# A change to a kernel

A Trainium2 kernel in Tile. Each change is traced through the code before it is run; then its result is given, and at the end why.

## The inputs

From the reference program:

~~~python
D_MODEL = 2048
BATCH = 1
SEQ = 256
DEPTH = 1
N_SUB = 3
D_FF = 5632
POOL_WINDOWS = (2, 4, 8, 16)
POOL_GROUPS = len(POOL_WINDOWS)
POOL_GROUP_W = D_MODEL // 8
POOL_W = POOL_GROUPS * POOL_GROUP_W
HEAD_DIM = 64
N_HEADS = 16
N_KV_HEADS = 2
GQA_GROUP = N_HEADS // N_KV_HEADS
WINDOW = 128
BLK = 128
NUM_BUCKETS = 32
MAX_EXACT = NUM_BUCKETS // 2
REL_MAX_DIST = 128
EPS = 1e-6
NEG_INF = -1e30
IN_SPLITS = (POOL_W, N_HEADS * HEAD_DIM, N_KV_HEADS * HEAD_DIM, N_KV_HEADS * HEAD_DIM, D_MODEL, D_MODEL)
IN_W = sum(IN_SPLITS)
kernel_name = "hybrid_pool_swa_gated_macaron_block"
_drawn_inputs = setup_inputs
def setup_inputs(seed: int = 0) -> dict:
    key = jax.random.key(seed)
    ks = jax.random.split(key, 24)
    L = DEPTH
    def dense(k, shape, fan_in):
        return jax.random.normal(k, shape, jnp.float32) * (fan_in ** -0.5)
    def gain(k, shape, s=0.05):
        return 1.0 + s * jax.random.normal(k, shape, jnp.float32)
    return {
        "x": jax.random.normal(ks[0], (BATCH, SEQ, D_MODEL), jnp.float32),
        "c": jax.random.normal(ks[1], (BATCH, D_MODEL), jnp.float32),
        "w_ada": dense(ks[2], (L, D_MODEL, 3 * N_SUB * D_MODEL), D_MODEL),
        "b_ada": 0.02 * jax.random.normal(ks[3], (L, 3 * N_SUB * D_MODEL), jnp.float32),
        "g_ffn1": gain(ks[4], (L, D_MODEL)),
        "w_ffn1_gu": dense(ks[5], (L, D_MODEL, 2 * D_FF), D_MODEL),
        "w_ffn1_down": dense(ks[6], (L, D_FF, D_MODEL), D_FF),
        "g_mix": gain(ks[7], (L, D_MODEL)),
        "w_in": dense(ks[8], (L, D_MODEL, IN_W), D_MODEL),
        "pool_mix": dense(ks[9], (L, POOL_GROUPS, POOL_GROUP_W, POOL_GROUP_W), POOL_GROUP_W),
        "pool_scale": gain(ks[10], (L, POOL_W), 0.1),
        "w_pool_up": dense(ks[11], (L, POOL_W, D_MODEL), POOL_W),
        "q_gain": gain(ks[12], (L, HEAD_DIM)),
        "k_gain": gain(ks[13], (L, HEAD_DIM)),
        "sinks": jax.random.normal(ks[14], (L, N_HEADS), jnp.float32),
        "rel_bias": 0.5 * jax.random.normal(ks[15], (NUM_BUCKETS, N_HEADS), jnp.float32),
        "w_attn_up": dense(ks[16], (L, N_HEADS * HEAD_DIM, D_MODEL), N_HEADS * HEAD_DIM),
        "w_o": dense(ks[17], (L, D_MODEL, D_MODEL), D_MODEL),
        "g_ffn2": gain(ks[18], (L, D_MODEL)),
        "w_ffn2_gu": dense(ks[19], (L, D_MODEL, 2 * D_FF), D_MODEL),
        "w_ffn2_down": dense(ks[20], (L, D_FF, D_MODEL), D_FF),
    }
def setup_inputs(seed=0):
    import zlib
    import numpy as np
    out = dict(_drawn_inputs(seed))
    spreads = {}
    factors = {'g_ffn1': 2.735,
     'g_mix': 3.112,
     'q_gain': 8.0,
     'k_gain': 8.0,
     'sinks': 21.376,
     'g_ffn2': 3.079}
    for name, (base, spread) in spreads.items():
        noise = np.random.default_rng([zlib.crc32(name.encode()), seed]).standard_normal(out[name].shape)
        drawn = base * np.exp(spread * noise) if base else spread * noise
        out[name] = __import__('jax').numpy.asarray(drawn.astype(out[name].dtype))
    for name, factor in factors.items():
        out[name] = (out[name] * factor).astype(out[name].dtype)
    return out
~~~

## The kernel

This version passes the check below. Parts that the changes do not touch are left out, as marked.

~~~python
from contextlib import ExitStack
import concourse.bass as bass
import concourse.tile as tile
from concourse import mybir
from concourse._compat import with_exitstack
from concourse.masks import make_identity
F32 = mybir.dt.float32
F32R = mybir.dt.float32r
BF16 = mybir.dt.bfloat16
AF = mybir.ActivationFunctionType
ALU = mybir.AluOpType
AX = mybir.AxisListType
P = 128
D = 2048
S = 256
T = S // P
DFF = 5632
KD = D // P
KF = DFF // P
NH, NKV, HD = 16, 2, 64
POOL_WINDOWS = (2, 4, 8, 16)
PW = 1024
GW = 256
EPS = 1e-6
NEG = -1e30
CW = 512
# ... lines 27 to 37 stand in the diff
                pool_mix, pool_scale, w_pool_up, q_gain, k_gain, sinks, rel_bias, w_attn_up,
                w_o, g_ffn2, w_ffn2_gu, w_ffn2_down, pool_w, onehot, out):
    nc = tc.nc
    pool = lambda name, bufs=1, **kw: ctx.enter_context(tc.tile_pool(name=name, bufs=bufs, **kw))
    const = pool("const")
    sb = pool("sb")
    ps = pool("ps", space=bass.MemoryType.PSUM)
    dram = pool("dram", space=bass.MemoryType.DRAM)
    uid = [0]
    def nm(s):
        uid[0] += 1
        return f"{s}_{uid[0]}"
    def t_(shape, tag, bufs=1, dt=F32):
        return sb.tile(list(shape), dt, tag=tag, bufs=bufs, name=nm(tag))
    cur, rr = [0], [0]
    def bank_at(i, shape):
        return ps.tile(list(shape), F32, tag=f"bank{i}", name=nm("bank"))
    def bank(shape=(P, CW)):
        rr[0] = (rr[0] + 1) % 4
        return bank_at((1 - cur[0]) * 4 + rr[0], shape)
    ident = const.tile([P, P], F32, name="ident")
    make_identity(nc, ident)
    ones_f = const.tile([P, P], F32, name="ones_f")
# ... lines 61 to 73 stand in the diff
        w = a.shape[1]
        hi = t_([P, w], "t2", T2, F32R)
        lo = t_([P, w], "t2", T2, F32R)
        nc.scalar.copy(hi, a)
        nc.vector.tensor_tensor(lo, a, hi.bitcast(F32), ALU.subtract)
# ... lines 79 to 85 stand in the diff
        m = mcol[:, j, k:k + n]
        nc.vector.tensor_reduce(m, d, AX.X, ALU.add)
        i, o = j // 3, j % 3
        bc = bcol[:, (2 * i + o) * KD + k:(2 * i + o) * KD + k + n]
        if o == 0:
            nc.vector.tensor_tensor(m, m, bc, ALU.add)
        else:
            nc.vector.scalar_tensor_tensor(out=m, in0=m, scalar=1.0, in1=bc, op0=ALU.add, op1=ALU.add)
            nc.vector.tensor_tensor(m, m, gcol[:, i * KD + k:i * KD + k + n], ALU.mult)
    def ada_item(j, c0, i, a):
        if i == 0:
            a.append(t_([P, SW], "acc", 2))
            if j % 3 == 2:
                nc.gpsimd.memset(a[0], 0.0)
                nc.sync.dma_start(a[0][0:1, :], b_ada[0:1, j * D + c0:j * D + c0 + SW])
        raw = t_([P, 2, SW], "raw", RAW)
        nc.sync.dma_start(raw, ada_v[:, 2 * i:2 * i + 2, j * D + c0:j * D + c0 + SW])
        for k in range(2):
            sc = cs[:, 2 * i + k:2 * i + k + 1]
            if i == k == 0 and j % 3 != 2:
                nc.vector.tensor_scalar_mul(a[0], raw[:, k, :], sc)
            else:
                nc.vector.scalar_tensor_tensor(out=a[0], in0=raw[:, k, :], scalar=sc, in1=a[0],
                                               op0=ALU.mult, op1=ALU.add)
        if i < 7:
# ... lines 111 to 130 stand in the diff
    class Set:
        def __init__(self, w, nk, cols, stat, flip=True):
            self.w, self.nk, self.stat = w, nk, stat
            c0, cw = self.cols = cols
            self.chunks = [(o, min(CW, cw - o)) for o in range(0, cw, CW)]
            if flip:
                cur[0] = 1 - cur[0]
            self.banks = [[bank_at(cur[0] * 4 + 2 * t + i, (P, w)) for i, (_, w) in enumerate(self.chunks)]
                          for t in range(T)]
        def load(self, k0, n):
            c0, cw = self.cols
# ... lines 142 to 148 stand in the diff
                wh, wl = wx[:, 0, :], wx[:, 1, :]
            else:
# ... lines 151 to 157 stand in the diff
            first, last = k == k0, k == (self.nk if k1 is None else k1) - 1
            sl = slice(t * P, (t + 1) * P)
            ch = [(i, slice(*self.chunks[i])) for i in range(len(self.chunks))]
            ch = [(i, slice(o.start, o.start + o.stop)) for i, o in ch if chunks is None or i in chunks]
            for i, o in ch:
                nc.tensor.matmul(self.banks[t][i], hi[:, sl], wh[:, o], start=first, stop=False)
            for i, o in ch:
                nc.tensor.matmul(self.banks[t][i], lo[:, sl], wh[:, o], start=False, stop=False)
            for i, o in ch:
                nc.tensor.matmul(self.banks[t][i], hi[:, sl], wl[:, o], start=False, stop=last)
        def step(self, k, raw_k, k0=0, k1=None):
            item = self.prep(k, raw_k)
            for t in range(T):
                self.mm(item, t, None, k0, k1)
    def run(s, hooks=None, k0=0, k1=None):
        grp = min(2 * SW // s.cols[1], 4)
        k1 = s.nk if k1 is None else k1
        for ka in range(k0, k1, grp):
            n = min(grp, k1 - ka)
            raw = s.load(ka, n)
            for k in range(n):
                s.step(ka + k, raw[:, k, :])
                if hooks and (ka + k) in hooks:
                    hooks[ka + k]()
            sidec[0] += sidec[1]
            while side and sidec[0] >= 1:
                sidec[0] -= 1
                side.pop(0)()
        return s.banks
    def pair_T(src, f0, dst_fn):
        b = bank()
        for f in range(2):
            for t in range(T):
                nc.tensor.transpose(b[:, (2 * f + t) * P:(2 * f + t + 1) * P], src(t, f0 + f), ident)
        dst_fn(f0, b)
    ssq = const.tile([P, T, 5], F32, name="ssq")
    nc.gpsimd.memset(ssq, 2 * EPS)
    st = const.tile([P, 8, T], F32, name="st")
    def sumsq(t, n):
        junk = t_([P, CW], "junk", 1, BF16)
        nc.scalar.activation(junk, x_sb[:, t, n * CW:(n + 1) * CW], AF.Square, scale=(D / 2) ** -0.5,
                             accum_out=ssq[:, t, n:n + 1])
    def rsqrt2(v2, s0, r0, a):
        nc.scalar.activation(s0, v2, AF.Sqrt, scale=0.5)
        nc.vector.reciprocal(r0, s0)
        if v2.shape[1] == 1:
            nc.vector.scalar_tensor_tensor(out=a, in0=v2, scalar=r0, in1=r0, op0=ALU.mult, op1=ALU.mult)
        else:
            nc.vector.tensor_tensor(a, r0, r0, ALU.mult)
            nc.vector.tensor_tensor(a, a, v2, ALU.mult)
        nc.vector.tensor_scalar(a, a, -0.25, 1.5, ALU.mult, ALU.add)
    def rstd(t):
        v2, s0, r0, a = (st[:, i, t:t + 1] for i in range(4))
        nc.vector.tensor_reduce(v2, ssq[:, t, :], AX.X, ALU.add)
        rsqrt2(v2, s0, r0, a)
    def scaled(n, t):
        xn = t_([P, CW], "t2", T2)
        nc.vector.tensor_scalar(xn, x_sb[:, t, n * CW:(n + 1) * CW], st[:, 2, t:t + 1], st[:, 3, t:t + 1],
                                ALU.mult, ALU.mult)
        return xn
    def h_T(xn):
        b = bank()
# ... lines 220 to 228 stand in the diff
            if fine:
                nc.vector.tensor_scalar(h[:, f, :], src, g_, b_, ALU.mult, ALU.add)
                nc.scalar.copy(hh[d(k, 1)], h[:, f:f + 1, :])
                nc.vector.tensor_tensor(hl[d(k, 1)], h[:, f:f + 1, :], hh[d(k, 1)].bitcast(F32), ALU.subtract)
            else:
                nc.scalar.activation(h[:, f, :], src, AF.Identity, scale=g_, bias=b_)
        if not fine:
            e = d(4 * n, 4)
            nc.scalar.copy(hh[e], h)
            nc.vector.tensor_tensor(hl[e], h, hh[e].bitcast(F32), ALU.subtract)
    def h_tok(n, t, jb, hh, hl):
# ... lines 240 to 264 stand in the diff
                nc.vector.tensor_tensor(x_sb[:, t, cs_], x_sb[:, t, cs_], y, ALU.add)
                after(t, (c0 + i * CW) // CW)
    def sqrt_table():
        nc.scalar.activation(st[:, 6, 0:1], ssq[:, 1, 1:2], AF.Sqrt)
    def tail(s, c0, jgate, after):
        items = []
# ... lines 271 to 292 stand in the diff
        n = nxt(lambda k: (hh[:, k, :], hl[:, k, :]))
        items = []
# ... lines 295 to 310 stand in the diff
        run(n, {5: ht(2), 9: ht(3)}, TAIL)
        return n.banks, hh, hl
    def store_T(src, f0, n, actT):
        def dst(f, b):
            k = f0 // P + f
            nc.scalar.copy(actT[:, k:k + 2, :].rearrange("p a b -> p (a b)"), b)
        return [lambda f=f: pair_T(lambda t, f: src[:, t, f * P:(f + 1) * P], f, dst) for f in range(0, n // P, 2)]
    def silu_to(sg, g):
        for t in range(T):
            for i in range(len(g[0])):
                nc.scalar.activation(sg[:, t, i * CW:(i + 1) * CW], g[t][i], AF.Silu)
    def times(sg, u):
        for t in range(T):
            for i in range(len(u[0])):
                a = sg[:, t, i * CW:(i + 1) * CW]
                nc.vector.tensor_tensor(a, u[t][i], a, ALU.mult)
    def hook(fs):
        return {3: lambda: [f() for f in fs]} if fs else None
    def ffn(w_gu, w_down, hh, hl, actT, f0, pend, sg, g, jgate, after):
        stat = lambda k: (hh[:, k, :], hl[:, k, :])
        while f0 < DFF:
            fw = min(SW, DFF - f0)
            if sg is None:
                if g is None:
                    g = run(Set(w_gu, KD, (f0, fw), stat), hook(pend))
                    pend = []
                sg = t_([P, T, fw], "sg", 1)
                silu_to(sg, g)
                g = None
            times(sg, run(Set(w_gu, KD, (DFF + f0, fw), stat), hook(pend)))
# ... lines 341 to 385 stand in the diff
    bcol = const.tile([P, KB], F32, name="bcol")
    grow = t_([KG, P], "t2", T2)
    for i, g in enumerate((g_ffn1, g_mix, g_ffn2, pool_scale)):
        n = g.shape[1] // P
        nc.sync.dma_start(grow[i * KD:i * KD + n, :], g[0].rearrange("(k p) -> k p", p=P))
    brow = t_([KB, P], "t2", T2)
    for i in range(3):
        nc.sync.dma_start(brow[2 * KD * i:2 * KD * (i + 1), :],
                          b_ada[0, 3 * i * D:(3 * i + 2) * D].rearrange("(k p) -> k p", p=P))
    for col, row in ((gcol, grow), (bcol, brow)):
        n = row.shape[0]
        b = bank((P, n))
        nc.tensor.transpose(b, row, ident[:n, :n])
        nc.vector.tensor_copy(col, b)
    psc = gcol[:, 3 * KD:]
    for t in range(T):
# ... lines 402 to 407 stand in the diff
    part = [actT[:, a:a + 8, :].rearrange("p a b -> p (a b)").rearrange("p (t n) -> p t n", t=T)
# ... lines 409 to 428 stand in the diff
                        h_tok(n + 1, t, 0, hh, hl)
            for t in range(T):
                for c_ in range(2):
                    a = part[i][:, t, c_ * CW:(c_ + 1) * CW]
                    b = s.banks[t][c_]
                    if n == 0:
                        nc.scalar.copy(a, b)
                    else:
                        nc.vector.tensor_tensor(a, b, a, ALU.add)
                    if n == 3 and i % 2 == 0:
                        nc.scalar.activation(a, a, AF.Silu)
                    if n == 3 and i % 2 == 1:
# ... lines 441 to 447 stand in the diff
    rel = const.tile([NB + 1, NH], F32, name="rel")
    nc.gpsimd.memset(rel[NB:NB + 1, :], NEG)
    nc.sync.dma_start(rel[0:NB, :], rel_bias)
    oh = t_([NB + 1, TOE], "t2", T2)
    nc.sync.dma_start(oh, onehot)
    toe = dram.tile([NH, TOE], F32, name="toe")
    def toeplitz():
        bt = bank((P, TOE))
        nc.tensor.matmul(bt[:NH, :], rel, oh, start=True, stop=True)
        rt = t_([NH, TOE], "t2", T2)
        nc.vector.tensor_copy(rt, bt[:NH, :])
        nc.sync.dma_start(toe, rt)
    toeplitz()
    sink = const.tile([P, NH], F32, name="sink")
    nc.sync.dma_start(sink, sinks[0:1, :].to_broadcast([P, NH]))
    gq = const.tile([P, 2], F32, name="gq")
    for hf in range(2):
        nc.sync.dma_start(gq[hf * HD:(hf + 1) * HD, 0:1], q_gain[0].rearrange("(p o) -> p o", o=1))
        nc.sync.dma_start(gq[hf * HD:(hf + 1) * HD, 1:2], k_gain[0].rearrange("(p o) -> p o", o=1))
    nc.vector.tensor_scalar_mul(gq[:, 0:1], gq[:, 0:1], HD ** -0.5)
    flip = const.tile([P, P], F32, name="flip")
    nc.gpsimd.memset(flip, 0.0)
    nc.gpsimd.affine_select(out=flip, in_=flip, compare_op=ALU.not_equal, fill=1.0, base=-(P - 1),
                            pattern=[[1, P]], channel_multiplier=1)
    def carve(o, *shape):
        n = 1
        for s_ in shape:
            n *= s_
        assert o + n <= KF * S
        a = big[:, o:o + n]
        if len(shape) == 2:
            return a.rearrange("p (a b) -> p a b", b=shape[1])
        return a.rearrange("p (a b c) -> p a b c", b=shape[1], c=shape[2])
    def evac(banks, dst):
        for t in range(T):
            for i, b in enumerate(banks[t]):
                w = b.shape[1]
                nc.scalar.copy(dst[:, t, i * CW:i * CW + w], b)
    b, hh, hl = transition(s, SW, 2, 3, lambda stat: Set(WI, KD, (QO, PW), stat, flip=False))
    big = t_([P, KF * S], "big", 1)
    q_sb = carve(0, T, PW)
    mixT = carve(0, 8, S)
    attnT = carve(2048, 8, S)
    u_sb = carve(4096, T, PW)
    kv_sb = carve(6144, T, 256)
    qT = carve(6656, 8, S)
    kT = carve(8704, NKV, S)
    vR = carve(9216, T, P)
    lg = carve(9472, 4, TOE)
    poolw = carve(9472, 4, TOE)
# ... lines 498 to 504 stand in the diff
    qs = const.tile([P, 6, T, NQK], F32, name="qs")
    def qk_norm():
        for t in range(T):
            for o, src, h0, nh in ((0, q_sb, 0, 8), (CW, q_sb, 8, 8), (0, kv_sb, NH, NKV)):
                w = nh * HD
                sq = t_([P, w], "t2", T2)
                nc.vector.tensor_tensor(sq, src[:, t, o:o + w], src[:, t, o:o + w], ALU.mult)
                nc.vector.tensor_reduce(qs[:, 0, t, h0:h0 + nh], sq.rearrange("p (h d) -> p h d", d=HD), AX.X, ALU.add)
        nc.vector.tensor_scalar(qs[:, 1], qs[:, 0], 2.0 / HD, 2 * EPS, ALU.mult, ALU.add)
        rsqrt2(qs[:, 1], qs[:, 2], qs[:, 3], qs[:, 4])
        nc.vector.tensor_tensor(qs[:, 5], qs[:, 3], qs[:, 4], ALU.mult)
        for t in range(T):
            q3 = q_sb[:, t, :].rearrange("p (h d) -> p h d", d=HD)
            nc.vector.tensor_tensor(q3, q3, qs[:, 5, t, 0:NH].unsqueeze(2).to_broadcast([P, NH, HD]), ALU.mult)
            k3 = kv_sb[:, t, 0:P].rearrange("p (h d) -> p h d", d=HD)
            nc.vector.tensor_tensor(k3, k3, qs[:, 5, t, NH:NQK].unsqueeze(2).to_broadcast([P, NKV, HD]), ALU.mult)
        for a in range(0, 8, 2):
            def dst(f0, b):
                nc.scalar.activation(qT[:, f0:f0 + 2, :].rearrange("p a b -> p (a b)"), b, AF.Copy, scale=gq[:, 0:1])
            pair_T(lambda t, f: q_sb[:, t, f * P:(f + 1) * P], a, dst)
        b = bank()
# ... lines 526 to 532 stand in the diff
        nc.scalar.activation(kT.rearrange("p a b -> p (a b)"), b, AF.Copy, scale=gq[:, 1:2])
        b = bank((P, S))
        for t in range(T):
            nc.tensor.matmul(b[:, t * P:(t + 1) * P], flip, kv_sb[:, t, P:2 * P], start=True, stop=True)
        nc.scalar.copy(vR.rearrange("p a b -> p (a b)"), b)
    HB = 4
# ... lines 539 to 555 stand in the diff
            nc.vector.tensor_tensor(m[:, blk, :], m[:, blk, :], sink[:, h0:h0 + HB], ALU.max)
            nc.vector.tensor_tensor(es[:, blk, :], sink[:, h0:h0 + HB], m[:, blk, :], ALU.subtract)
        nc.vector.tensor_scalar_mul(ng, m, -1.0)
        nc.scalar.activation(es, es, AF.Exp)
        for i in range(HB):
            for blk, (a, e) in enumerate(((0, S), (S, TOE))):
                nc.scalar.activation(l[:, i, a:e], l[:, i, a:e], AF.Exp, bias=ng[:, blk, i:i + 1],
                                     accum_out=sm[:, blk, i:i + 1])
        nc.vector.tensor_tensor(dn, sm, es, ALU.add)
        nc.vector.reciprocal(rc, dn)
        for i in range(HB):
            for blk, (a, e) in enumerate(((0, S), (S, TOE))):
                nc.vector.tensor_scalar_mul(l[:, i, a:e], l[:, i, a:e], rc[:, blk, i:i + 1])
    def heads_out(h0):
        l, kv = lg, h0 // 8
        pT = t_([P, 3, HB, P], "sg", 1)
        for i in range(HB):
            b = bank((P, TOE))
            for g in range(3):
                nc.tensor.transpose(b[:, g * P:(g + 1) * P], l[:, i, g * P:(g + 1) * P], ident)
            nc.scalar.copy(pT[:, :, i, :], b.rearrange("p (g q) -> p g q", g=3))
        b1 = bank((P, 2, P))
        b0 = bank((P, 2, P))
        for hf in range(2):
            r = slice(hf * HD, (hf + 1) * HD)
            vs = slice(kv * HD, (kv + 1) * HD)
            nc.tensor.matmul(b1[r], vR[:, 1, vs], pT[:, 0, hf::2, :], start=True, stop=False)
            nc.tensor.matmul(b1[r], vR[:, 0, vs], pT[:, 1, hf::2, :], start=False, stop=True)
            nc.tensor.matmul(b0[r], vR[:, 0, vs], pT[:, 2, hf::2, :], start=True, stop=True)
        a = h0 // 2
        nc.vector.tensor_copy(attnT[:, a:a + 2, P:2 * P], b1)
        nc.vector.tensor_copy(attnT[:, a:a + 2, 0:P], b0)
    def pooling():
        pT_ = t_([P, 8, S], "sg", 1)
        for a in range(0, 8, 2):
            b = bank((P, 2, S))
            g = a // 2
            for f in range(2):
                lhs = lambda t: u_sb[:, t, (a + f) * P:(a + f + 1) * P]
                nc.tensor.matmul(b[:, f, :], lhs(0), poolw[:, g, 0:S], start=True, stop=False)
                nc.tensor.matmul(b[:, f, P:S], lhs(1), poolw[:, g, S:TOE], start=False, stop=True)
            nc.vector.tensor_copy(pT_[:, a:a + 2, :], b)
        pm = t_([P, 8, GW], "raw", RAW)
        nc.sync.dma_start(pm, pool_mix[0].rearrange("g (k p) d -> p (g k) d", p=P))
        for g in range(4):
            for dd in range(2):
                b = bank((P, S))
                for k in range(2):
                    nc.tensor.matmul(b, pm[:, 2 * g + k, dd * P:(dd + 1) * P], pT_[:, 2 * g + k, :],
                                     start=k == 0, stop=k == 1)
                a = 2 * g + dd
                nc.scalar.activation(mixT[:, a, :], b, AF.Copy, scale=psc[:, a:a + 1])
    evac(run(Set(WI, KD, (UO, PW), hstat), {6: qk_norm}), u_sb)
    def sig(banks, s):
        for t in range(T):
            for i in range(2):
                nc.scalar.activation(s[:, t, i * CW:(i + 1) * CW], banks[t][i], AF.Sigmoid)
        return s
    H = lambda f, h0: (lambda: f(h0))
    hk = {1: pooling, 3: H(heads, 0), 9: lambda: (heads_out(0), heads(4)), 15: H(heads_out, 4)}
    hk2 = {1: H(heads, 8), 7: lambda: (heads_out(8), heads(12)), 13: H(heads_out, 12)}
# ... lines 617 to 629 stand in the diff
                nc.vector.tensor_tensor(a, ya[t][i], a, ALU.mult)
                nc.vector.tensor_tensor(a, a, sa[:, t, i * CW:(i + 1) * CW], ALU.add)
        def tr(sgb=sgb, half_=half_):
            def dst(f, b):
                k = half_ * 8 + f
                nc.scalar.copy(mT[:, k:k + 2, :].rearrange("p a b -> p (a b)"), b)
# ... lines 636 to 651 stand in the diff
        pass
_INS = ['x', 'c', 'w_ada', 'b_ada', 'g_ffn1', 'w_ffn1_gu', 'w_ffn1_down', 'g_mix', 'w_in', 'pool_mix',
        'pool_scale', 'w_pool_up', 'q_gain', 'k_gain', 'sinks', 'rel_bias', 'w_attn_up', 'w_o',
        'g_ffn2', 'w_ffn2_gu', 'w_ffn2_down']
_OUTS = [((1, S, D), 'float32')]
def _shape_constants():
    import numpy as np
    pw = np.zeros((4, P, TOE), np.float32)
    for g, w in enumerate(POOL_WINDOWS):
        full = np.zeros((S, S), np.float64)
        for t in range(S):
            lo = max(t + 1 - w, 0)
            full[lo:t + 1, t] = 1.0 / min(t + 1, w)
            full[t, t] -= 1.0
        pw[g, :, 0:S] = full[0:P]
        pw[g, :, S:] = full[P:, P:]
    n = np.arange(TOE) - (P - 1)
    nf = np.maximum(n, 1).astype(np.float32)
    ex = NB // 2
    large = ex + (np.log(nf / ex) / np.log(128 / ex) * (NB - ex)).astype(np.int32)
    bucket = np.where(n < ex, n, np.minimum(large, NB - 1))
    oh = np.zeros((NB + 1, TOE), np.float32)
    for a in range(TOE):
        oh[bucket[a] if 0 <= n[a] < 128 else NB, a] = 1.0
    return pw, oh
def kernel(**inputs):
    import numpy as _np
    import concourse.bacc as _bacc
    import concourse.tile as _tile
    from concourse import mybir as _mybir
# ... lines 682 to 684 left out
    for name in _INS:
        a = _np.ascontiguousarray(inputs[name])
        arrays[f"in_{name}_dram"] = a
        args.append(nc.dram_tensor(f"in_{name}_dram", a.shape, _mybir.dt.from_np(a.dtype), kind="ExternalInput").ap())
    for name, a in zip(("pool_w", "onehot"), _shape_constants()):
        arrays[f"const_{name}_dram"] = a
        args.append(nc.dram_tensor(f"const_{name}_dram", a.shape, _mybir.dt.from_np(a.dtype), kind="ExternalInput").ap())
    for i, (shape, dtype) in enumerate(_OUTS):
        dt = _mybir.dt.from_np(_np.dtype(dtype))
        args.append(nc.dram_tensor(f"out_{i}_dram", shape, dt, kind="ExternalOutput").ap())
# ... lines 695 to 698 left out
~~~

## The check

Each version is built for the chip and then run in the instruction-level simulator with its race detector on. The run must end, and the outputs must be finite and agree with the reference within bounds. A version can fail by a data race, a semaphore race, a deadlock, NaN or inf, wrong values, a read of memory that it has not written, or a refusal by the build. The simulator fills memory that was never written with NaN and refuses most reads of bytes that still belong to an earlier tile. Tile gives a tile its slot at its first write; tiles of one tag take their slots in the order in which the code first writes them, while other ready work may be reordered; a deadlock over slots is found when the kernel is built.

## Change 1, to the kernel above

~~~diff
--- before.py
+++ after.py
@@ -27,11 +27,9 @@
 SW = 1024
 NB = 32
 TOE = 384
-RAW = 5
-T2 = 4
+RAW = 6
+T2 = 3
 TAIL = 4
-KPE = 8
-XAT = 4
 NS = 6
 @with_exitstack
 def trunk_layer(ctx, tc, x, c, w_ada, b_ada, g_ffn1, w_ffn1_gu, w_ffn1_down, g_mix, w_in,
@@ -61,13 +59,13 @@
     nc.gpsimd.memset(ones_f, 1.0)
     ones = const.tile([P, P], F32R, name="ones")
     nc.vector.tensor_copy(ones, ones_f)
-    half = const.tile([P, P], F32R, name="half")
-    nc.vector.tensor_scalar_mul(half, ones_f, 0.5)
-    c_sb = const.tile([P, KD], F32, name="c_sb")
-    nc.sync.dma_start(c_sb, c[0].rearrange("(p k) -> p k", p=P))
+    c_row = t_([KD, P], "t2", T2)
+    nc.sync.dma_start(c_row, c[0].rearrange("(k p) -> k p", p=P))
+    cb = bank((P, KD))
+    nc.tensor.transpose(cb, c_row, ident[:KD, :KD])
     cs = const.tile([P, KD], F32, name="cs")
-    nc.scalar.activation(cs, c_sb, AF.Silu)
-    ada_v = w_ada[0].rearrange("(p k) n -> p k n", p=P)
+    nc.scalar.activation(cs, cb, AF.Silu)
+    ada_v = w_ada[0].rearrange("(k p) n -> p k n", p=P)
     mcol = const.tile([P, 9, KD], F32, name="mcol")
     gates = {}
     def acc_sum(b, a, lhs):
@@ -79,7 +77,7 @@
         nc.tensor.matmul(b, lhs, hi, start=True, stop=False)
         nc.tensor.matmul(b, lhs, lo, start=False, stop=True)
     def mod_col(j, b, c0):
-        k, n = c0 // P, CW // P
+        k, n = c0 // P, b.shape[1] // P
         d = t_([P, n, P], "t2", T2)
         nc.vector.tensor_tensor(d, b.rearrange("p (a q) -> p a q", a=n),
                                 ident.unsqueeze(1).to_broadcast([P, n, P]), ALU.mult)
@@ -111,20 +109,19 @@
             return
         for o in range(0, SW, CW):
             b = bank()
-            acc_sum(b, a[0][:, o:o + CW], half if j in (2, 8) else ones)
+            acc_sum(b, a[0][:, o:o + CW], ones)
             if j % 3 == 2:
                 if j not in gates:
                     gates[j] = t_([P, D], "gate", 1)
-                nc.scalar.copy(gates[j][:, c0 + o:c0 + o + CW], b)
+                nc.scalar.activation(gates[j][:, c0 + o:c0 + o + CW], b, AF.Copy, scale=1.0 if j == 5 else 0.5)
             else:
                 mod_col(j, b, c0 + o)
     side, sidec = [], [0, 0]
     def ada_side(js, rate):
         sidec[:] = [0, rate]
-        for j in js:
-            for c0 in range(0, D, SW):
-                a = []
-                side.extend(lambda j=j, c0=c0, i=i, a=a: ada_item(j, c0, i, a) for i in range(8))
+        for j, c0 in js:
+            a = []
+            side.extend(lambda j=j, c0=c0, i=i, a=a: ada_item(j, c0, i, a) for i in range(8))
     def flush():
         while side:
             side.pop(0)()
@@ -142,7 +139,7 @@
             raw = t_([P, n, cw], "raw", RAW)
             nc.sync.dma_start(raw, self.w[k0 * P:(k0 + n) * P, c0:c0 + cw].rearrange("(k p) n -> p k n", p=P))
             return raw
-        def prep(self, k, raw_k, extra=False):
+        def prep(self, k, raw_k, extra=False, fine=False):
             c0, cw = self.cols
             if extra:
                 wx = t_([P, 2, cw], "sg", 1, F32R)
@@ -151,7 +148,10 @@
                 wh = t_([P, cw], "wh", 3, F32R)
                 wl = t_([P, cw], "wl", 3, F32R)
             nc.scalar.copy(wh, raw_k)
-            nc.vector.tensor_tensor(wl, raw_k, wh.bitcast(F32), ALU.subtract)
+            step = CW if fine else cw
+            for o in range(0, cw, step):
+                e = slice(o, o + step)
+                nc.vector.tensor_tensor(wl[:, e], raw_k[:, e], wh[:, e].bitcast(F32), ALU.subtract)
             return k, wh, wl, self.stat(k)
         def mm(self, item, t, chunks=None, k0=0, k1=None):
             k, wh, wl, (hi, lo) = item
@@ -220,9 +220,9 @@
         for f in range(4):
             nc.tensor.transpose(b[:, f * P:(f + 1) * P], xn[:, f * P:(f + 1) * P], ident)
         return b
-    def h_mod(b, n, t, jb, hh, hl, fine=False):
+    def h_mod(b, n, t, jb, hh, hl, fine=False, fs=range(4)):
         h = t_([P, 4, P], "t2", T2)
-        ks = [(f, 4 * n + f) for f in range(4)]
+        ks = [(f, 4 * n + f) for f in fs]
         d = lambda k, w: (slice(None), slice(k, k + w), slice(t * P, (t + 1) * P))
         for f, k in ks:
             g_, b_, src = mcol[:, jb + 1, k:k + 1], mcol[:, jb, k:k + 1], b[:, f * P:(f + 1) * P]
@@ -240,25 +240,28 @@
         h_mod(h_T(scaled(n, t)), n, t, jb, hh, hl)
     def new_h():
         return t_([P, KD, S], "hh", 1, F32R), t_([P, KD, S], "hl", 1, F32R)
-    def split_stat(src, alloc):
+    def split_stat(src, kept=None):
         cache = {}
+        def halves(hi, lo, k, n):
+            nc.scalar.copy(hi, src[:, k:k + n, :])
+            nc.vector.tensor_tensor(lo, src[:, k:k + n, :], hi.bitcast(F32), ALU.subtract)
+            return hi, lo
         def stat(k):
-            g = k // 2
-            if g not in cache:
-                cache.pop(g - 2, None)
-                n = min(2, src.shape[1] - 2 * g)
-                hi, lo = alloc()
-                nc.scalar.copy(hi[:, :n, :], src[:, 2 * g:2 * g + n, :])
-                nc.vector.tensor_tensor(lo[:, :n, :], src[:, 2 * g:2 * g + n, :], hi[:, :n, :].bitcast(F32), ALU.subtract)
-                cache[g] = (hi, lo)
-            hi, lo = cache[g]
-            return hi[:, k % 2, :], lo[:, k % 2, :]
+            ka = k - k % 2
+            c = cache if kept is None or not 4 <= k < 4 + KD else kept[2]
+            if ka not in c:
+                n = min(2, src.shape[1] - ka)
+                if c is cache:
+                    hl_ = [t_([P, 2, S], tag, 2, F32R)[:, :n, :] for tag in ("sh", "sl")]
+                else:
+                    hl_ = [a[:, ka - 4:ka - 2, :] for a in kept[:2]]
+                c[ka] = halves(*hl_, ka, n)
+            hi, lo = c[ka]
+            return hi[:, k - ka, :], lo[:, k - ka, :]
         return stat
-    def small_split():
-        return t_([P, 2, S], "sh", 2, F32R), t_([P, 2, S], "sl", 2, F32R)
-    def residual(banks, c0, jgate, after, toks=range(T)):
+    def residual(banks, c0, jgate, after, toks=range(T), chunks=range(2)):
         for t in toks:
-            for i in range(2):
+            for i in chunks:
                 cs_ = slice(c0 + i * CW, c0 + (i + 1) * CW)
                 y = t_([P, CW], "t2", T2)
                 nc.vector.tensor_tensor(y, banks[t][i], gates[jgate][:, cs_], ALU.mult)
@@ -271,22 +274,23 @@
         for ka in range(s.nk - TAIL, s.nk, 2):
             raw = s.load(ka, 2)
             for k in range(2):
-                items.append(s.prep(ka + k, raw[:, k, :], extra=len(items) == TAIL - 1))
+                items.append(s.prep(ka + k, raw[:, k, :], extra=len(items) == TAIL - 1, fine=True))
         for i in range(2):
             for it in items:
                 s.mm(it, 0, (i,))
         residual(s.banks, c0, jgate, after, (0,))
         yield
-        for it in items:
-            s.mm(it, 1)
+        for i in range(2):
+            for it in items:
+                s.mm(it, 1, (i,))
+        residual(s.banks, c0, jgate, after, (1,), (0,))
         yield
-        residual(s.banks, c0, jgate, after, (1,))
+        residual(s.banks, c0, jgate, after, (1,), (1,))
     def transition(s, c0, jgate, jb, nxt):
         tl = tail(s, c0, jgate, sumsq)
         next(tl)
         rstd(0)
         xn = scaled(0, 0)
-        xn2 = scaled(1, 0)
         next(tl)
         hh, hl = new_h()
         h_mod(h_T(xn), 0, 0, jb, hh, hl, True)
@@ -295,16 +299,16 @@
         for ka in range(0, TAIL, 2):
             raw = n.load(ka, 2)
             for k in range(2):
-                items.append(n.prep(ka + k, raw[:, k, :], extra=len(items) == TAIL - 1))
-        next(tl, None)
-        rstd(1)
-        xn = scaled(0, 1)
-        b2 = h_T(xn2)
+                items.append(n.prep(ka + k, raw[:, k, :], extra=len(items) == TAIL - 1, fine=True))
+            if ka == 0:
+                next(tl, None)
+                rstd(1)
+                xn = scaled(0, 1)
         for it in items:
             n.mm(it, 0)
         h_mod(h_T(xn), 0, 1, jb, hh, hl, True)
-        h_mod(b2, 1, 0, jb, hh, hl)
-        h_tok(1, 1, jb, hh, hl)
+        for t in range(T):
+            h_tok(1, t, jb, hh, hl)
         for it in items:
             n.mm(it, 1)
         ht = lambda m: (lambda: [h_tok(m, t, jb, hh, hl) for t in range(T)])
@@ -341,45 +345,42 @@
             pend = store_T(sg, f0, fw, actT)
             sg = None
             f0 += fw
-        s = Set(w_down, KF, (0, SW), split_stat(actT, small_split))
+        kept = (*new_h(), {})
+        s = Set(w_down, KF, (0, SW), split_stat(actT, kept))
         b = run(s, hook(pend))
         residual(b, 0, jgate, after)
         if jgate == 2:
             sqrt_table()
-        s = Set(w_down, KF, (SW, SW), split_stat(actT, small_split))
+        s = Set(w_down, KF, (SW, SW), split_stat(actT, kept))
         run(s, None, 0, KF - TAIL)
         flush()
         return s
     x_sb = const.tile([P, T, D], F32, name="x_sb")
-    def ada_block(n, kpe):
+    def ada_block(c0, w, shared):
         acc, banks = [], []
-        def f(i):
-            raw = t_([P, 2, 2, CW], "raw", RAW)
+        nk = SW // w
+        def f(k0):
+            raw = t_([P, nk, 2, w], "raw", RAW)
             for j in (1, 0):
-                o = j * D + n * CW
-                nc.sync.dma_start(raw[:, :, j, :], ada_v[:, 2 * i:2 * i + 2, o:o + CW])
-            if i == 0:
-                banks.extend(bank() for _ in range(2))
-                acc.append(t_([P, 2, CW], "acc", 2))
-            for k in range(2):
-                kk = 2 * i + k
-                sc = cs[:, kk:kk + 1]
-                if kk < kpe:
+                nc.sync.dma_start(raw[:, :, j, :], ada_v[:, k0:k0 + nk, j * D + c0:j * D + c0 + w])
+            if k0 == 0:
+                banks.extend(bank((P, w)) for _ in range(2))
+                acc.append(t_([P, 2, w], "acc", 2))
+            for kk in range(k0, k0 + nk):
+                sc, r = cs[:, kk:kk + 1], raw[:, kk - k0]
+                if shared and kk % 2 == 0:
                     for j in range(2):
-                        nc.tensor.matmul(banks[j], sc.to_broadcast([P, P]), raw[:, k, j, :], start=kk == 0, stop=False)
-                elif kk == kpe:
-                    nc.vector.tensor_scalar_mul(acc[0], raw[:, k], sc)
+                        nc.tensor.matmul(banks[j], sc.to_broadcast([P, P]), r[:, j, :], start=kk == 0, stop=False)
+                elif kk == (1 if shared else 0):
+                    nc.vector.tensor_scalar_mul(acc[0], r, sc)
                 else:
-                    nc.vector.scalar_tensor_tensor(out=acc[0], in0=raw[:, k], scalar=sc, in1=acc[0],
+                    nc.vector.scalar_tensor_tensor(out=acc[0], in0=r, scalar=sc, in1=acc[0],
                                                    op0=ALU.mult, op1=ALU.add)
-            if i == 7:
+            if k0 + nk == KD:
                 for j in (1, 0):
-                    nc.tensor.matmul(banks[j], ones_f, acc[0][:, j, :], start=kpe == 0, stop=True)
-                    mod_col(j, banks[j], n * CW)
-        return [lambda i=i: f(i) for i in range(8)]
-    first = ada_block(0, KPE)
-    for f in first[:XAT]:
-        f()
+                    nc.tensor.matmul(banks[j], ones_f, acc[0][:, j, :], start=not shared, stop=True)
+                    mod_col(j, banks[j], c0)
+        return [lambda k0=k0: f(k0) for k0 in range(0, KD, nk)]
     nc.sync.dma_start(x_sb, x[0].rearrange("(t p) d -> p t d", p=P))
     KG, KB = 3 * KD + PW // P, 6 * KD
     gcol = const.tile([P, KG], F32, name="gcol")
@@ -402,6 +403,8 @@
         for n in range(4):
             sumsq(t, n)
         rstd(t)
+    for f in ada_block(0, 256, True):
+        f()
     hh, hl = new_h()
     hstat = lambda k: (hh[:, k, :], hl[:, k, :])
     actT = t_([P, KF, S], "big", 1)
@@ -409,20 +412,24 @@
             for a in (20, 28, 36, 12, None, 4)[:NS] if a]
     part.insert(4, t_([P, T, SW], "sg", 1))
     cols = [(i // 2 * SW + i % 2 * DFF, SW) for i in range(NS)]
-    for f in first[XAT:]:
-        f()
+    xT = [h_T(scaled(0, t)) for t in range(T)]
     for t in range(T):
-        h_mod(h_T(scaled(0, t)), 0, t, 0, hh, hl, True)
+        h_mod(xT[t], 0, t, 0, hh, hl, True, (0, 1))
     for n in range(4):
-        nxt = ada_block(n + 1, 0) if n < 3 else []
+        nxt = ada_block((n + 1) * CW, CW, False) if n < 3 else []
         for i in range(NS):
             s = Set(w_ffn1_gu[0], KD, cols[i], hstat)
             for q in range(2):
                 k0 = 4 * n + 2 * q
+                if n == i == 0 and q == 1:
+                    for f in ada_block(256, 256, True):
+                        f()
+                    for t in range(T):
+                        h_mod(xT[t], 0, t, 0, hh, hl, True, (2, 3))
                 raw = s.load(k0, 2)
                 for k in range(2):
                     s.step(k0 + k, raw[:, k, :], 4 * n, 4 * n + 4)
-                if nxt:
+                if nxt and (n or i):
                     nxt.pop(0)()
                 if n < 3 and 2 * i + q == 8:
                     for t in range(T):
@@ -441,7 +448,7 @@
                         g = part[i - 1][:, t, c_ * CW:(c_ + 1) * CW]
                         nc.vector.tensor_tensor(g, a, g, ALU.mult)
     pend = sum((store_T(part[2 * i], i * SW, SW, actT) for i in range(NS // 2)), [])
-    ada_side([2, 4, 3, 7], 0.76)
+    ada_side([(j, c) for j in (2, 4, 3) for c in (0, SW)] + [(7, 0)], 0.74)
     s = ffn(w_ffn1_gu[0], w_ffn1_down[0], hh, hl, actT, NS // 2 * SW, pend, part[4] if NS == 5 else None, None, 2, sumsq)
     WI = w_in[0]
     QO, KO, UO, GA, GB = PW, PW + NH * HD, 0, PW + NH * HD + 2 * NKV * HD, PW + NH * HD + 2 * NKV * HD + D
@@ -498,7 +505,7 @@
     sa_ = carve(4096, T, SW)
     mT = carve(6144, KD, S)
     nc.sync.dma_start(poolw, pool_w.rearrange("g p n -> p g n"))
-    ada_side([5, 6], 0.42)
+    ada_side([(j, c) for j in (5, 6) for c in (0, SW)] + [(7, SW)], 0.56)
     evac(b, q_sb)
     evac(run(Set(WI, KD, (KO, 256), hstat)), kv_sb)
     NQK = NH + NKV
@@ -526,7 +533,7 @@
         for kv in range(NKV):
             for t in range(T):
                 o = kv * S + (T - 1 - t) * P
-                kd = t_([P, 2, HD], "kd", 2)
+                kd = t_([P, 2, HD], "t2", T2)
                 for r in range(2):
                     nc.vector.tensor_copy(kd[:, r, :], kv_sb[:, t, kv * HD:(kv + 1) * HD])
                 nc.tensor.matmul(b[:, o:o + P], kd.rearrange("p a b -> p (a b)"), flip, start=True, stop=True)
@@ -539,17 +546,18 @@
     am = const.tile([P, 8, 2, HB], F32, name="am")
     def heads(h0):
         l, kv = lg, h0 // 8
-        bias = t_([P, HB, S], "bias", 1)
-        nc.sync.dma_start(bias, bass.AP(tensor=toe[:].tensor, offset=toe[:].offset + h0 * TOE,
-                                        ap=[[1, P], [TOE, HB], [1, S]]))
+        bias = [t_([P, 2, S], "sh", 2) for _ in range(2)]
+        for i in range(2):
+            nc.sync.dma_start(bias[i], bass.AP(tensor=toe[:].tensor, offset=toe[:].offset + (h0 + 2 * i) * TOE,
+                                               ap=[[1, P], [TOE, 2], [1, S]]))
         for i in range(HB):
             h = h0 + i
             r = slice((h % 2) * HD, (h % 2 + 1) * HD)
             b = bank((P, TOE))
             nc.tensor.matmul(b[:, 0:S], qT[r, h // 2, P:2 * P], kT[r, kv, :], start=True, stop=True)
             nc.tensor.matmul(b[:, S:TOE], qT[r, h // 2, 0:P], kT[r, kv, P:2 * P], start=True, stop=True)
-            nc.vector.tensor_tensor(l[:, i, 0:S], b[:, 0:S], bias[:, i, :], ALU.add)
-            nc.vector.tensor_tensor(l[:, i, S:TOE], b[:, S:TOE], bias[:, i, 0:P], ALU.add)
+            nc.vector.tensor_tensor(l[:, i, 0:S], b[:, 0:S], bias[i // 2][:, i % 2, :], ALU.add)
+            nc.vector.tensor_tensor(l[:, i, S:TOE], b[:, S:TOE], bias[i // 2][:, i % 2, 0:P], ALU.add)
         m, ng, sm, es, rc, dn = (am[:, i] for i in range(6))
         for blk, (a, e) in enumerate(((0, S), (S, TOE))):
             nc.vector.tensor_reduce(m[:, blk, :], l[:, :, a:e], AX.X, ALU.max)
@@ -617,13 +625,13 @@
     for half_ in range(2):
         c0 = half_ * SW
         sa = sig(run(Set(WI, KD, (GA + c0, SW), hstat), hk), sa_)
-        yp = run(Set(w_pool_up[0], 8, (c0, SW), split_stat(mixT, small_split)))
+        yp = run(Set(w_pool_up[0], 8, (c0, SW), split_stat(mixT)))
         for t in range(T):
             for i in range(2):
                 a = sa[:, t, i * CW:(i + 1) * CW]
                 nc.vector.tensor_tensor(a, yp[t][i], a, ALU.mult)
         sgb = sig(run(Set(WI, KD, (GB + c0, SW), hstat), hk2 if half_ == 0 else None), t_([P, T, SW], "sg", 1))
-        ya = run(Set(w_attn_up[0], 8, (c0, SW), split_stat(attnT, small_split)))
+        ya = run(Set(w_attn_up[0], 8, (c0, SW), split_stat(attnT)))
         for t in range(T):
             for i in range(2):
                 a = sgb[:, t, i * CW:(i + 1) * CW]
@@ -636,16 +644,16 @@
             for f in range(0, 8, 2):
                 pair_T(lambda t, f: sgb[:, t, f * P:(f + 1) * P], f, dst)
         hk = {3: tr}
-    residual(run(Set(w_o[0], KD, (0, SW), split_stat(mT, small_split)), hk), 0, 5, sumsq)
+    residual(run(Set(w_o[0], KD, (0, SW), split_stat(mT)), hk), 0, 5, sumsq)
     sqrt_table()
-    s = Set(w_o[0], KD, (SW, SW), split_stat(mT, small_split))
+    s = Set(w_o[0], KD, (SW, SW), split_stat(mT))
     run(s, None, 0, KD - TAIL)
     flush()
     ov = out[0].rearrange("(t p) d -> p t d", p=P)
     def store(t, n):
         nc.sync.dma_start(ov[:, t, n * CW:(n + 1) * CW], x_sb[:, t, n * CW:(n + 1) * CW])
     g, hh, hl = transition(s, SW, 5, 6, lambda stat: Set(w_ffn2_gu[0], KD, (0, SW), stat, flip=False))
-    ada_side([8], 0.15)
+    ada_side([(8, 0), (8, SW)], 0.15)
     actT = t_([P, KF, S], "big", 1)
     s = ffn(w_ffn2_gu[0], w_ffn2_down[0], hh, hl, actT, 0, [], None, g, 8, store)
     for _ in tail(s, SW, 8, store):
~~~

### Trace

1. Hunks in order.
- Constants: `RAW` 5→6, `T2` 4→3; `KPE`, `XAT` are gone.
- `c` now goes through `c_row` (t2) and a transpose in `cb`; `ada_v` becomes `(k p)`.
- `half` is gone; the 0.5 moves into the gate copy's `scale`.
- `mod_col` takes its width from the bank.
- `ada_side` takes (j, c0) pairs.
- `prep` gets `fine`, `h_mod` gets `fs`, and `split_stat` gets `kept`, held in tags hh/hl.
- `residual` gets `chunks`; `tail` and `transition` are reordered.
- `ada_block(c0, w, shared)` returns closures. Columns 0:256 run early, 256:512 run inside the first Set, and the rest are popped one per half step, now gated by `(n or i)`.
- `xT` keeps two banks. `kd` moves to t2, `bias` to two `sh` tiles.
- The side lists move half of j=7 to the second phase.

2. Layout of c. `c_row` is [16,128] with row k holding c[k*128+p]. The transpose gives cb[p,k], and `ada_v` uses the same `(k p)` order, so scale and weight rows match. The transpose writes a [128,16] PSUM output from SBUF inputs, and `ident[:KD, :KD]` is its identity. This is legal.

3. Gate factor. j in (2, 8) previously used `half`. Now the scale is 0.5 unless j==5, and gates are only j=2, 5, 8. The factors are equal.

4. Space, in bytes per partition.
- Const: ident, ones_f, ones, flip 2048; cs 64; mcol 576; ssq 40; st 64; x_sb 16384; gcol 224; bcol 384; rel 64; sink 64; gq 8; qs 864; am 256. Sum 21040.
- sb: t2 6144; raw 49152; acc 8192; wh and wl 24576; sg 8192; gate 8192; hh and hl 32768; sh and sl 8192; big 45056; junk 1024. Sum 191488.
- Total 212528, against about 208 KiB. The SBUF page of the Trainium skill gives about 208 KiB usable. It fits by about 300 bytes; rounding gq and ssq up to 32-byte multiples costs 48 of them.

5. Do the `xT` banks collide with the first Set? With cur=0, `bank()` yields tags 4 to 7: cb bank5, gcol 6, bcol 7, the first block 4 and 5, xT 6 and 7. The Set flips cur to 1 and takes 4,5 for t=0 and 6,7 for t=1. So the t=1 matmuls of k=0,1 must wait for the `(2, 3)` reads of `xT`, which come later in the code. Those reads need `ada_block(256, 256, True)`, whose banks are in 0 to 3, plus raw, acc and t2 slots. None of these wait for the blocked matmuls, which hold only two of three wh/wl slots and read hh at k=0,1, while `h_mod` writes k=2,3. Other ready work may go ahead, so no cycle forms.

6. Shared accumulation. For `shared`, even kk go to the PE with start at kk=0. DVE starts acc at kk=1, and the final `ones_f` matmul has start=False, stop=True. Unshared starts DVE at kk=0 and the final matmul has start=True. Each j has its own bank. `nk` is 4 for w=256 and 2 for w=512. The sums are complete.

7. Are the columns of `mcol` ready when `h_tok` reads them? For n=0, `nxt = ada_block(512, 512, False)`, so nk = 2 and `range(0, KD, nk)` gives 8 closures. Only the last, k0=14, satisfies `k0 + nk == KD` and runs `mod_col`, which writes mcol[:, 0:2, 4:8].
Pops at n=0 under `if nxt and (n or i)`, counted by 2*i+q:
- index 0, 1: i=0, so `(n or i)` is 0 and there is no pop;
- index 2, 3, 4, 5, 6, 7: pops 1 to 6;
- index 8 (i=4, q=0): pop 7, which is k0=12.
Then, in the same trip, `if n < 3 and 2 * i + q == 8:` is true and `h_tok(n + 1, t, 0, hh, hl)` runs for both t. Pop 8, holding the `mod_col`, comes only at index 9.

8. What does that call read? `h_tok(1, t, 0, ...)` calls `h_mod` with fs = range(4), so k is 4 to 7 and jb is 0: `mcol[:, jb + 1, k:k + 1]` and `mcol[:, jb, k:k + 1]`, used as scale and bias of `nc.scalar.activation(h[:, f, :], src, AF.Identity, scale=g_, bias=b_)`. Writers of mcol before this point: the two 256-wide blocks, covering k = 0 to 3 of j=0,1. The side items for j=2,4,3,7 start after this loop and touch other rows. There is no memset of `mcol`. So these bytes have never been written. The dependency tracker orders a read after earlier writers only; here the writer is later in the code, so it is ordered after the read instead. In the previous text pops ran at indices 0 to 8, nine chances for eight closures, with the write inside the eighth.

9. For n=1 and n=2, `(n or i)` is always true, so the eighth pop is at index 7, before index 8. The defect is in n=0 alone, and it is reached on every schedule.

10. `kept`. k from 4 to 19 fills slices 0 to 15 of the new hh/hl in the first down run, and the second run reuses them through `kept[2]`. The slot of the ffn's hh frees after its last gate/up run, and `transition` takes new tiles only after the second run's k=19. Both ends are even, so pairs do not straddle. This holds.

11. `tail` and `transition`. Chunk 0 of t=1 is added at the second `next`, chunk 1 at the third, and `rstd(1)` follows it. `n.mm(it, 1)` comes after both reads of s.banks[1]. Live t2 tiles are xn plus one y, within three slots.

12. `bias` as two `sh` tiles: hooks run heads only in Sets with `hstat`, so no live `sh` pair of a split competes. `bias[i // 2][:, i % 2, :]` maps heads 0 to 3 correctly. Each `kd` is consumed at once by its matmul.

13. Side lists. The first has 56 items, with gate 2 complete after 16 pops, while the ffn's gate/up runs give 40*0.74, about 29. `(7, SW)` is finished by the flush before jb=6. Nothing is lost.

14. Weighing: the only fault found is the read in step 8, certain on every schedule. Since unwritten memory holds NaN, it would also spread as NaN, but the first event is the read of mcol[:, 0:2, 4:8] before any write. The forecast is a failure by an unwritten read.

Verdict before the run: it reads memory that it has not written, or goes out of bounds (chance of passing: 4 in 100).

### Result

The version read memory that it had not written, or went out of bounds.

~~~text
RuntimeError: Attempt to read data for sbuf tensor mcol_81 (id: 11) accessed memory that's uninitialized
~~~

## Trying a fix

Steps 7 and 8 found this: `mcol_81` is the `mcol` tile, and the uninitialized bytes are columns 4 to 7, read by `h_tok` at index 8 before pop 8. A repair can fit eight pops into indices up to 8 at n=0; admitting index 1 does so.

~~~diff
--- before.py
+++ after.py
@@ -430,5 +430,5 @@
                 for k in range(2):
                     s.step(k0 + k, raw[:, k, :], 4 * n, 4 * n + 4)
-                if nxt and (n or i):
+                if nxt and (n or i or q):
                     nxt.pop(0)()
                 if n < 3 and 2 * i + q == 8:
~~~

At n=0 the pops now fall at indices 1 to 8, so the eighth closure writes `mcol` before `h_tok` in the same trip. Its banks are chosen at i=0 and first written at i=4, both with cur=1, so tags 0 to 3 stay clear of that Set. The new risk is one more `raw` and `acc` request near the delayed `xT` work; the first pop uses only DVE. A second, hidden fault remains possible, but seems unlikely. Chance of passing: 88 in 100.

The patched version passed the check.

The pass confirms that closure eight's `mod_col` now precedes `h_tok` at index 8; the patched version was not run on a chip. The patch cures the fault and gives up only the skip at index 1. Popping twice at one of indices 2 to 7 would also put eight pops before the read, but it was not run: its banks would still be chosen at index 2 with cur=0, from tags 4 to 7, which the Set at i=4 takes too, so their first write would have to wait for that Set's banks. Against "one more `raw` and `acc` request", the eight pops merely start one index earlier; against "uses only DVE", the first pop also calls `nc.sync.dma_start` twice.

## Why change 1 failed

The rule comes from the code: outside a run-time loop, as here where Python loops unroll everything, a writer that is traced later cannot feed an earlier read. Before the change `if nxt:` popped at indices 0 to 7, so the eighth closure had run when index 8 was reached, with one index to spare; the skip at i=0 cost two. A chip would be harmed too (not run), since scale and bias for those columns would be whatever SBUF held.

The trace in hindsight. Steps 7 and 8 decided it, and the run bore them out. Step 8's aside that pops ran at indices 0 to 8 in the previous text is off by one: its eight closures were used up at indices 0 to 7. Recounts agree: 21040 + 191488 = 212528 bytes, under about 208 KiB by about 300; 40 groups at 0.74 give 29 pops; 56 side items. The program was built, so the narrow space total in step 4 and the slot order in step 5 drew no refusal. Step 5 leaned on other work overtaking the blocked t=1 matmuls; the build and the pass of the patched version, which keeps that structure, support it for the builder.

To carry over. When a change skips trips of a loop that drains a list of deferred closures, count the pops up to the first reader of what the last closure writes, separately for each outer trip in which the condition skips differently, here the first.
